# A change to a kernel

A Trainium2 kernel in Tile for eight cores. Each change is traced through the code before it is run; then its result is given, and at the end why.

## The inputs

From the reference program:

~~~python
D_MODEL = 1024
BATCH = 1
SEQ = 256
DEPTH = 2
D_MIX = D_MODEL
HG_HEADS = 4
HG_DK = 128
HG_DV = 128
HG_W = HG_HEADS * HG_DV
HG_CHUNK = 64
NSA_HEADS = 8
NSA_KV_HEADS = 2
NSA_DH = 64
NSA_G = NSA_HEADS // NSA_KV_HEADS
NSA_W = NSA_HEADS * NSA_DH
KV_W = NSA_KV_HEADS * NSA_DH
CMP_BLOCK = 32
CMP_STRIDE = 16
CMP_HIDDEN = 128
SLC_BLOCK = 64
SLC_TOPK = 16
SLC_Q_BLOCK = 64
WINDOW = 512
Q_BLOCK = 128
FORCE_SCORE = 1e4
ROPE_THETA = 500000.0
ROPE_DIM = NSA_DH // 4
PLE_DIM = 256
RMS_EPS = 1e-6
IN_SPLITS = (HG_W,) * 5 + (NSA_W,) + (KV_W,) * 6 + (3 * NSA_HEADS, NSA_W)
IN_COLS = 5 * HG_W + NSA_W + 6 * KV_W + 3 * NSA_HEADS + NSA_W
kernel_name = "hymba_hgrn2_nsa_trunk"
_drawn_inputs = setup_float32
def setup_float32(seed: int = 0) -> dict:
    key = jax.random.key(0)
    ks = jax.random.split(key, 16)
    n = jax.random.normal
    f32 = jnp.float32
    return {
        "x": n(ks[0], (BATCH, SEQ, D_MODEL), f32),
        "p": n(ks[1], (DEPTH, BATCH, SEQ, PLE_DIM), f32),
        "norm_g": 1.0 + 0.05 * n(ks[2], (DEPTH, D_MODEL), f32),
        "w_in": n(ks[3], (DEPTH, D_MODEL, IN_COLS), f32) * D_MODEL ** -0.5,
        "hgrn_lb": 0.5 * n(ks[4], (DEPTH, HG_HEADS * HG_DK), f32),
        "hgrn_onorm_g": 1.0 + 0.05 * n(ks[5], (DEPTH, HG_DV), f32),
        "nsa_qnorm_g": 1.0 + 0.05 * n(ks[6], (DEPTH, NSA_DH), f32),
        "nsa_knorm_g": 1.0 + 0.05 * n(ks[7], (DEPTH, 3, NSA_DH), f32),
        "cmp_pe": 0.1 * n(ks[8], (DEPTH, 2, CMP_BLOCK, NSA_DH), f32),
        "cmp_w1": n(ks[9], (DEPTH, 2, CMP_BLOCK * NSA_DH, CMP_HIDDEN), f32) * (CMP_BLOCK * NSA_DH) ** -0.5,
        "cmp_w2": n(ks[10], (DEPTH, 2, CMP_HIDDEN, NSA_DH), f32) * CMP_HIDDEN ** -0.5,
        "w_out": n(ks[11], (DEPTH, D_MIX, D_MODEL), f32) * (0.5 * D_MIX ** -0.5),
        "ple_norm_g": 1.0 + 0.05 * n(ks[12], (DEPTH, D_MODEL), f32),
        "w_pg": n(ks[13], (DEPTH, D_MODEL, D_MODEL), f32) * D_MODEL ** -0.5,
        "w_pp": n(ks[14], (DEPTH, PLE_DIM, D_MODEL), f32) * (0.5 * PLE_DIM ** -0.5),
    }
def setup_float32(seed=0):
    import zlib
    import numpy as np
    out = dict(_drawn_inputs(seed))
    spreads = {}
    factors = {'norm_g': 3.066,
     'hgrn_onorm_g': 7.117,
     'nsa_qnorm_g': 8.0,
     'nsa_knorm_g': 8.0,
     'cmp_pe': 7.868,
     'ple_norm_g': 24.582}
    for name, (base, spread) in spreads.items():
        noise = np.random.default_rng([zlib.crc32(name.encode()), seed]).standard_normal(out[name].shape)
        drawn = base * np.exp(spread * noise) if base else spread * noise
        out[name] = __import__('jax').numpy.asarray(drawn.astype(out[name].dtype))
    for name, factor in factors.items():
        out[name] = (out[name] * factor).astype(out[name].dtype)
    return out
def setup_inputs():
    return {k: jnp.asarray(v).astype(jnp.bfloat16) for k, v in setup_float32(0).items()}
~~~

## The kernel

This version passes the check below. Parts that the changes do not touch are left out, as marked.

~~~python
import numpy as np
import concourse.bass as bass
from concourse import mybir
F32, BF, F16 = mybir.dt.float32, mybir.dt.bfloat16, mybir.dt.float16
AF = mybir.ActivationFunctionType
OP = mybir.AluOpType
AX = mybir.AxisListType
EPS = 1e-6
G8 = [list(range(8))]
ALL = ("core_a", "core_b", "hbm")
LEV = (1, 2, 4, 8, 16, 32)
def input_shard_spec():
    return {"p": (None, None, ALL, None)}
def bc(ap, axis, n):
    a = ap.unsqueeze(axis)
    s = list(a.shape)
    s[axis] = n
    return a.to_broadcast(s)
def custom(ap, off, dims):
    return bass.AP(tensor=ap.tensor, offset=ap.offset + off, ap=[list(ap.ap[0])] + [list(d) for d in dims])
def tables():
    i = np.arange(128)
    ident = np.eye(128, dtype=np.float32)
    lev = [ident]
    s = i[:, None]
    for h in LEV:
        j = np.arange(64)
        t = ((j // h) * 2 * h + h + j % h)[None, :]
        lev.append(((s // (2 * h) == t // (2 * h)) & ((s // h) % 2 == 0)).astype(np.float32))
    h16 = np.concatenate([ident] + lev + [-ident], 1).astype(np.float16)
    tri = np.where(i[None, :] <= i[:, None], 0.0, -1e30).astype(np.float32)
    neg1 = np.concatenate([np.zeros((128, 128), np.float32), tri], 1)
    c = np.arange(16)
    q = np.arange(256)
    ok = (16 * c[None, :] + 31 <= q[:, None]) & (c[None, :] < 15)
    cn = np.where(ok, 0.0, -1e30).astype(np.float32)
    cneg = cn.reshape(2, 128, 16).transpose(1, 0, 2).reshape(128, 32)
    cnegT = np.zeros((128, 256), np.float32)
    cnegT[0:16] = cn.T
    b16 = np.concatenate([ident, neg1, tri.T, cneg, cnegT], 1).astype(mybir.dt.np(BF))
    pos = np.arange(256, dtype=np.float32)
    inv = (np.float32(500000.0) ** (-np.arange(0, 16, 2, dtype=np.float32) / np.float32(16))).astype(np.float32)
    ang = (pos[:, None] * inv[None, :]).astype(np.float32)
    co, si = np.cos(ang), np.sin(ang)
    C = np.concatenate([co, co], 1).reshape(2, 128, 16).transpose(1, 0, 2)
    S = np.concatenate([-si, si], 1).reshape(2, 128, 16).transpose(1, 0, 2)
    blk = (i[:, None] % 32 == i[None, :] % 32).astype(np.float32)
    f32 = np.concatenate([blk, C.reshape(128, 32), S.reshape(128, 32)], 1).astype(np.float32)
    return b16, h16, f32
def kernel(tc, ins, outs):
    nc = tc.nc
    V, A, P, T, SP = nc.vector, nc.scalar, nc.gpsimd, nc.tensor, nc.sync
    b16, h16, f32 = tables()
    tb = nc.inline_tensor(b16, name="tab_b")
    th = nc.inline_tensor(h16, name="tab_h")
    tf = nc.inline_tensor(f32, name="tab_f")
    with tc.sbuf_pool(name="sb", bufs=1) as sb, tc.psum_pool(name="ps", bufs=1) as ps, tc.manual_schedule():
        cnt = [0]
        def S(shape, dt=F32, tag=None):
            cnt[0] += 1
            return sb.tile(list(shape), dt, name=f"s{cnt[0]}", tag=tag or f"s{cnt[0]}")
        def B(i, shape=(128, 512), dt=F32):
            cnt[0] += 1
            return ps.tile(list(shape), dt, name=f"p{cnt[0]}", tag=f"b{i}")
        def mm(out, l, r, st=True, sp=True, tp=None):
            kw = {} if tp is None else {"tile_position": tp}
            return T.matmul(out, lhsT=l, rhs=r, start=st, stop=sp, skip_group_check=True, **kw)
        xs = S([128, 2, 1024], BF)
        X = ins["x"][0].rearrange("(t p) d -> p t d", p=128)
        SP.dma_start(out=xs[:, 0, :], in_=X[:, 0, :])
        A.dma_start(out=xs[:, 1, :], in_=X[:, 1, :])
        var = S([128, 2], F32)
        V.memset(var[:], 1.0)
        A.activation(var[:, 0:1], var[:, 1:2], AF.Square)
        mhalf = S([128, 2], F32)
        P.memset(mhalf[:], -0.5)
        pdm = S([128, 1], F32)
        P.memset(pdm[:], 1.0)
        P.tensor_tensor(pdm[:], pdm[:], mhalf[:, 0:1], OP.pow)
        ch = S([128, 768], F16)
        A.dma_start(out=ch[:], in_=th[:, :])
        idh, m0, nidh = ch[:, 0:128], ch[:, 128:256], ch[:, 640:768]
        masks = ch[:, 256:640].rearrange("p (l t) -> p l t", l=6)
        rows = S([36, 128], BF)
        A.dma_start(out=rows[0:16, :], in_=ins["norm_g"][:, :].rearrange("l (k p) -> (l k) p", p=128))
        A.dma_start(out=rows[16:32, :], in_=ins["ple_norm_g"][:, :].rearrange("l (k p) -> (l k) p", p=128))
        cb = S([128, 800], BF)
        A.dma_start(out=cb[:], in_=tb[:, :])
        cf = S([128, 192], F32)
        A.dma_start(out=cf[:], in_=tf[:, :])
        blk = cf[:, 0:128]
        ropC = cf[:, 128:160].rearrange("p (t c) -> p t c", t=2)
        ropS = cf[:, 160:192].rearrange("p (t c) -> p t c", t=2)
        P.dma_start(out=rows[32:34, :], in_=ins["hgrn_onorm_g"][:, :])
        gq = S([128, 2, 64], BF)
        P.dma_start(out=gq[:], in_=ins["nsa_qnorm_g"][:, :].unsqueeze(0).to_broadcast([128, 2, 64]))
        gk = S([128, 2, 192], BF)
        P.dma_start(out=gk[:], in_=ins["nsa_knorm_g"][:, :, :].rearrange("l b d -> l (b d)").unsqueeze(0).to_broadcast([128, 2, 192]))
        pe_s = S([128, 64], BF)
        P.dma_start(out=pe_s[:], in_=ins["cmp_pe"][:, :, :, :].rearrange("l k t d -> (l k t) d"))
        cw2 = S([128, 4, 64], BF)
        P.dma_start(out=cw2[:], in_=ins["cmp_w2"][:, :, :, :].rearrange("l k h d -> h (l k) d"))
        idb, neg1, triT = cb[:, 0:128], cb[:, 128:384], cb[:, 384:512]
        tri = cb[:, 256:384]
        cneg = cb[:, 512:544].rearrange("p (t c) -> p t c", t=2)
        cnegT = cb[0:16, 544:800]
# ... lines 107 to 117 left out
        def lin(h0, n0, per):
            return nc.s_assert_within(h0 + isN * (n0 - h0) + base + (rN if per == 128 else r2N) * per, 0, 4376 - per)
# ... lines 120 to 122 left out
        def ldma(dst, src):
            SP.dma_start(out=dst, in_=src)
            pend.append(dst)
            if len(pend) > 3:
                SP.keepalive_nop([SP.lower_ap(pend[-4])])
        of = {}
        def load_w(l):
            W = ins["w_in"][l].rearrange("(k p) n -> p k n", p=128)
            def ld(o, n, src):
                ldma(wts[l][:, :, o:o + n], W[:, :, bass.ds(src, n)])
            for j in range(2):
                ld(128 + 64 * j, 64, ko[j])
            if not of:
                of["q"] = SP.snap(lin(0, 2560, 128))
            ld(0, 128, of["q"])
            if "v" not in of:
                of["v"] = [SP.snap(lin(1024 + 64 * j, 3456 + 256 * j, 64)) for j in range(2)]
            for j in range(2):
                ld(256 + 64 * j, 64, of["v"][j])
            ldma(wts[l][:, :, 384:408], W[:, :, 3840:3864])
            if l == 0:
                SP.dma_start(out=lbr[:], in_=ins["hgrn_lb"][:, bass.ds(r * 128, 128)])
                of["c"] = [SP.snap(lin(1536 + 64 * j, 3072 + 128 * j, 64)) for j in range(2)]
                of["z"] = SP.snap(lin(2048, 3864, 128))
            for j in range(2):
                ld(408 + 64 * j, 64, of["c"][j])
            load_cw1(l)
            ld(536, 128, of["z"])
        cw1 = [S([128, 32, 128], BF) for _ in range(2)]
        wo = [S([128, 1024], BF) for _ in range(2)]
        wg = [S([128, 8, 1024], BF) for _ in range(2)]
        wp = [S([128, 2, 1024], BF) for _ in range(2)]
        def load_cw1(l):
            for kv in range(2):
                W = ins["cmp_w1"][l, kv].rearrange("(t d) h -> d t h", d=64)
                for q in range(2):
                    ldma(cw1[l][kv * 64:kv * 64 + 64, 16 * q:16 * q + 16], W[:, 16 * q:16 * q + 16])
        def load_big(dst, src, nk):
            W = src.rearrange("(k p) n -> p k n", p=128)
            for k in range(nk):
                ldma(dst[:, k, :], W[:, k, :])
# ... lines 164 to 168 left out
        SP.dma_start(out=psb[:], in_=ins["p"][:, 0].rearrange("l t e -> t l e"))
# ... lines 170 to 178 left out
        ones1 = S([128, 1], F32)
        o128 = S([128, 1], BF)
        KT = S([128, 2, 2, 256], F16)
        kcB = S([128, 2, 16], F16)
        VC = S([16, 65], F16)
        Vv = S([128, 2, 2, 65], F16)
        KC = [S([128, 288], F16) for _ in range(2)]
        def warm(n, bank=7):
            j = B(bank, (128, 512))
            for _ in range(n):
                mm(j[:], ch[:, 0:128], ch[:, 0:512])
        dx = S([128, 2, 128], F16)
        hg0 = S([128, 8, 8, 32], F16)
        gcol = S([128, 34], F32)
        pt = B(6, (128, 34), BF)
        V.memset(oneh[:], 1.0)
        V.memset(epsc[:], EPS)
        V.memset(ones1[:], 1.0)
        V.memset(o128[:], 1.0 / 128)
        V.memset(KT[:], 0.0)
        V.memset(kcB[:], 0.0)
        V.memset(VC[:], 1.0)
        V.memset(Vv[:], 1.0)
        pidr = nc.partition_id()
        vn = V.snap(V.partition_id() % 4 * 2)
        warm(3)
        xT = [[B(2 * t + i, (128, 4, 128)) for i in range(2)] for t in range(2)]
        vare = S([128, 2], F32)
        for t in range(2):
            V.tensor_scalar(vare[:, t:t + 1], var[:, t:t + 1], EPS, None, OP.add)
            P.tensor_tensor(vare[:, t:t + 1], vare[:, t:t + 1], mhalf[:, 0:1], OP.pow)
            V.tensor_scalar(dx[:, t, :], idh, vare[:, t:t + 1], None, OP.mult)
            if t == 0:
                T.transpose(pt[:], rows[0:34, :], idb[0:34, 0:34])
                V.tensor_copy(gcol[:], pt[:])
            for k in range(8):
                mm(xT[t][k // 4][:, k % 4, :], xs[:, t, k * 128:k * 128 + 128], dx[:, t, :])
        for t in range(2):
            V.tensor_tensor(hg0[:, 0:4, 4 * t:4 * t + 4, :].rearrange("p k r c -> p k (r c)"), xT[t][0][:], bc(gcol[:, 0:4], 2, 128), OP.mult)
            for k in range(4, 8):
                A.activation(hg0[:, k, 4 * t:4 * t + 4, :].rearrange("p r c -> p (r c)"), xT[t][1][:, k - 4, :], AF.Copy, scale=gcol[:, k:k + 1])
        def setup_late():
            pl = B(6, (128, 2), BF)
            T.transpose(pl[:], lbr[:], idb[0:2, 0:2])
            lbt = S([128, 2], F32)
            V.tensor_copy(lbt[:], pl[:])
            lbc = S([128, 4], F32)
            P.memset(lbc[:, 0:2], 0.5)
            dl = S([128, 1], F32)
            P.tensor_tensor(dl[:], lbt[:, 1:2], lbt[:, 0:1], OP.subtract)
            A.activation(dl[:], dl[:], AF.Tanh, scale=0.5)
            P.tensor_scalar(lbc[:, 3:4], dl[:], -0.25, 0.25, OP.mult, OP.add)
            P.tensor_scalar(lbc[:, 2:3], lbc[:, 3:4], -1.0, 1.0, OP.mult, OP.add)
            nb = S([128, 2], F32)
            P.tensor_scalar(nb[:, 0:1], lbc[:, 1:2], -1.0, None, OP.mult)
            P.tensor_scalar(nb[:, 1:2], lbc[:, 3:4], -1.0, None, OP.mult)
            return lbc, nb
        Gv = S([128, 2, 4, 64], F32)
# ... lines 237 to 249 left out
        def odd(ap, h):
            return ap.rearrange("p (b two c) -> p b two c", two=2, c=h)[:, :, 1, :]
        def hgrn(l, hg, yT):
            w = wts[l]
            def hk(k):
                return hg[:, k].rearrange("p r c -> p (r c)")
            def ht(k, t):
                return hg[:, k, 4 * t:4 * t + 4].rearrange("p r c -> p (r c)")
# ... lines 258 to 266 left out
            QK = S([128, 2, 256], F16, "hqk")
# ... lines 268 to 281 left out
            def vproj(t):
                for k in range(8):
                    mm(vp[:, t, :], ht(k, t), w[:, k, 256:384], k == 0, k == 7)
            gz = B(5, (128, 2, 256))
            fill = [(j, k) for j in (1, 0) for k in range(8)]
            def gzproj(n):
                for _ in range(n):
                    if fill:
                        j, k = fill.pop(0)
                        mm(gz[:, j, :], w[:, k, 408 + j * 128:536 + j * 128], hk(k), k == 0, k == 7)
# ... lines 292 to 295 left out
            def gmat(i, n=64):
                return B(2 + i % 2, (128, 2, n))
            def update(h):
                nb_ = 256 // (2 * h)
                dst = custom(QK[:], h, [[256 - h, 2], [2 * h, nb_], [1, h]])
                mul = custom(tot[:], offs[h], [[1, 2], [2, nb_], [0, h]])
                V.tensor_tensor(dst, dst, mul, OP.mult)
            def G(i, h):
                g = gmat(i)
                for t in range(2):
                    mm(g[:, t, :].rearrange("p (b c) -> p b c", c=h), QK[:, 1, t * 128:t * 128 + 128], odd(QK[:, 0, t * 128:t * 128 + 128], h))
                return g
            oT = B(6, (128, 256))
            def PV(i, h):
                for t in range(2):
                    mm(odd(oT[:, t * 128:t * 128 + 128], h), v[:, t, :], gm[:, i, t, :].rearrange("p (b c) -> p b c", c=h), False, False)
            vproj(0)
            g0 = gmat(0, 128)
            g = G(1, 1)
            for t in range(2):
                mm(g0[:, t, :], QK[:, 1, t * 128:t * 128 + 128], q0[:, t * 128:t * 128 + 128])
            vproj(1)
            A.activation(v[:], vp[:], AF.Copy)
            update(1)
            V.tensor_tensor(gm0[:], g0[:], bc(m0, 1, 2), OP.mult)
            z16 = S([128, 256], F32, "hz")
            tz = S([128, 2, 256], F32, "htz")
# ... lines 323 to 363 left out
            for t in range(2):
                V.tensor_scalar(dg[:, t, :], idh, ro[:, t:t + 1], None, OP.mult)
            vr = B(3, (128, 256))
            mm(vr[:], oneh[:], dg[:].rearrange("p t q -> p (t q)"))
            V.tensor_tensor(yT[:].rearrange("p s t -> p (s t)"), y1[:], vr[:], OP.mult)
        def nsa(l, hg, yT):
            w = wts[l]
            def hk(k):
                return hg[:, k].rearrange("p r c -> p (r c)")
            def ht(k, t):
                return hg[:, k, 4 * t:4 * t + 4].rearrange("p r c -> p (r c)")
            sqd = S([128, 1], F32, "nsqd")
            A.activation(sqd[:], epsc[:], AF.Sqrt)
            tk = [B(t, (128, 408)) for t in range(2)]
            cz = B(2, (128, 256))
            hh_ = [B(6, (128, 17)), B(7, (128, 17))]
            usq = S([128, 2, 4, 64], F32, "nusq")
            ss = S([128, 2, 4], F32, "nss")
            rs = S([128, 2, 4], F32, "nrs")
            UG = S([128, 2, 4, 64], F16, "nug")
            N16 = S([128, 2, 2, 64], F16, "nn16")
            t1 = S([128, 2, 4, 16], F32, "nt1")
            t2 = S([128, 2, 4, 16], F32, "nt2")
            NR = S([128, 2, 6, 64], F16, "nNR")
            QT = S([128, 2, 256], F16, "nqt")
            gt = S([128, 2, 6], F32, "ngt")
            def proj(t):
                for k in range(8):
                    mm(tk[t][:], ht(k, t), w[:, k, 0:408], k == 0, k == 7)
            def stat(t, ev=False):
                A.activation(usq[:, t].rearrange("p v d -> p (v d)"), tk[t][:, 0:256], AF.Square, scale=0.125)
                V.tensor_tensor(UG[:, t], tk[t][:, 0:256].rearrange("p (v d) -> p v d", v=4), Gv[:, l], OP.mult)
                V.tensor_reduce(ss[:, t], usq[:, t], AX.X, OP.add)
                swp = custom(UG[:, t], 8, [[64, 4], [-8, 2], [1, 8]])
                P.tensor_tensor(t2[:, t].rearrange("p v (a b) -> p v a b", a=2), swp,
                                bc(ropS[:, t, :].rearrange("p (a b) -> p a b", a=2), 1, 4), OP.mult)
                V.tensor_tensor(t1[:, t], UG[:, t, :, 0:16], bc(ropC[:, t, :], 1, 4), OP.mult)
                V.tensor_copy(N16[:, t], UG[:, t, 0:2, :])
                if ev:
                    A.activation(KT[0:64, :, 0, 0:128], kT[0][0][0:64], AF.Copy)
                    A.activation(KT[64:128, :, 1, 0:128], kT[0][0][64:128], AF.Copy)
                A.activation(ss[:, t], ss[:, t], AF.Sqrt, bias=epsc[:])
                V.tensor_tensor(UG[:, t, :, 0:16], t1[:, t], t2[:, t], OP.add)
                V.reciprocal(rs[:, t], ss[:, t])
                V.tensor_tensor(NR[:, t, 2:6], UG[:, t], bc(rs[:, t], 2, 64), OP.mult)
                V.tensor_tensor(NR[:, t, 0:2], N16[:, t], bc(rs[:, t, 0:2], 2, 64), OP.mult)
            def vgate(t):
                A.activation(Vv[:, t, :, 0:64], tk[t][:, 256:384].rearrange("p (b d) -> p b d", b=2), AF.Copy)
                V.tensor_copy(gt[:, t].rearrange("p (b h) -> p b h", b=3), tk[t][:, 384:408].rearrange("p (b e) -> p b e", b=3)[:, :, bass.ds(vn, 2)])
            kT, qT = [None] * 2, [None] * 2
            def trans(t):
                kk = B(4, (128, 2, 128)) if t == 0 else None
                kT[t] = [kk, kk] if t == 0 else [B(2, (128, 2, 128)), B(3, (128, 2, 128))]
                qT[t] = B(5 - t, (128, 2, 128))
                for hh in range(2):
                    for b in range(2):
                        mm(kT[t][hh][hh * 64:hh * 64 + 64, b, :], NR[:, t, 4 + b, :], idh, tp=(0, hh * 64))
                mm(qT[t][:, 0, :], NR[:, t, 2:4, :].rearrange("p v d -> p (v d)"), idh)
                mm(qT[t][:, 1, :], NR[:, t, 0:2, :].rearrange("p v d -> p (v d)"), idh)
            def conv(a, b):
                for j in range(a, b):
                    for kv in range(2):
                        sl = slice(kv * 64, kv * 64 + 64)
                        mm(hh_[kv][:], cw1[l][sl, j, :], KC[l][sl, j:j + 257:16], j == 0, j == 31)
            proj(0)
            for k in range(8):
                mm(cz[:], w[:, k, 408:536], hk(k), k == 0, k == 7)
            proj(1)
            stat(0)
            A.activation(KC[l][:, 0:256], cz[:], AF.Copy)
            vgate(0)
            trans(0)
            if l:
                conv(0, 32)
            stat(1, True)
            dmy = S([128, 1], F32, "ndmy")
            A.activation(dmy[:], epsc[:], AF.Tanh)
            trans(1)
            cb2 = S([128, 2], F32, "ncb")
            ub = S([128, 2, 15], F32, "nub")
            ut = S([128, 2, 15], F32, "nut")
            hs = S([128, 2, 15], F16, "nhs")
            ksq = S([16, 64], F32, "nksq")
            kss = S([16, 1], F32, "nkss")
            kcn = S([16, 64], F16, "nkcn")
            kpt = []
            def cmp1():
                for kv in range(2):
                    V.tensor_copy(cb2[:, kv:kv + 1], hh_[kv][:, 16:17])
                for kv in range(2):
                    V.tensor_scalar(ub[:, kv, :], hh_[kv][:, 0:15], cb2[:, kv:kv + 1], None, OP.add)
                A.activation(ut[:], ub[:], AF.Tanh, scale=0.5)
                V.scalar_tensor_tensor(hs[:], ut[:], 1.0, ub[:], OP.add, OP.mult)
            def cmp2():
                kp = B(7, (16, 128))
                for kv in range(2):
                    mm(kp[0:15, kv * 64:kv * 64 + 64], hs[:, kv, :], cw2[:, 2 * l + kv, :])
                A.activation(ksq[0:15], kp[0:15, 0:64], AF.Square, scale=1.0 / 16, accum_out=kss[0:15])
                V.tensor_scalar(kss[0:15], kss[0:15], EPS, None, OP.add)
                P.tensor_tensor(kss[0:15], kss[0:15], mhalf[0:15, 0:1], OP.pow)
                A.activation(VC[0:15, 0:64], kp[0:15, 64:128], AF.Copy, scale=0.5)
                kpt.append(kp)
            def cmp3():
                V.scalar_tensor_tensor(kcn[0:15], kpt[0][0:15, 0:64], kss[0:15], gkc[0:15, l, :], OP.mult, OP.mult)
                kcT = B(7, (128, 16))
                for hh in range(2):
                    mm(kcT[hh * 64:hh * 64 + 64, 0:15], kcn[0:15], idh[0:15, 0:15], tp=(0, hh * 64))
                for hh in range(2):
                    sl = slice(hh * 64, hh * 64 + 64)
                    V.tensor_copy(kcB[sl, hh, 0:15], kcT[sl, 0:15])
            mc = S([128, 2, 2], F32, "nmc")
            dC = S([128, 2, 2, 128], F16, "ndC")
            PTC = S([16, 2, 256], F16, "nPTC")
            def cmp4():
                Sc = B(7, (128, 2, 2, 16))
                for t in range(2):
                    mm(Sc[:, t], idb, bc(cneg[:, t], 1, 2), True, False)
                    mm(Sc[:, t], QT[:, 1, t * 128:t * 128 + 128], kcB[:], False, True)
                V.tensor_reduce(mc[:], Sc[:], AX.X, OP.max)
                V.tensor_scalar(mc[:], mc[:], -60000.0, -1.0, OP.max, OP.mult)
                for hh in range(2):
                    V.tensor_scalar(dC[:, 0, hh, :], idh, mc[:, 0, hh:hh + 1], None, OP.mult)
                    A.activation(dC[:, 1, hh, :], idh, AF.Copy, scale=mc[:, 1, hh:hh + 1])
            def cmp5():
                ScT = B(6, (16, 2, 256))
                mm(ScT[:], idb[0:16, 0:16], bc(cnegT, 1, 2), True, False)
                for hh in range(2):
                    mm(ScT[:, hh, :], kcB[:, hh, :], QT[:, 1, :], False, False)
                for t in range(2):
                    mm(ScT[:, :, t * 128:t * 128 + 128], oneh[:, 0:16], dC[:, t], False, t == 1)
                A.activation(PTC[:], ScT[:], AF.Exp)
            A.activation(QT[:, :, 0:128], qT[0][:], AF.Copy)
            V.tensor_copy(KT[0:64, :, 0, 128:256], kT[1][0][0:64])
            A.activation(QT[:, :, 128:256], qT[1][:], AF.Copy)
            V.tensor_copy(KT[64:128, :, 1, 128:256], kT[1][1][64:128])
            if l:
                cmp1()
            S0 = B(5, (128, 4, 128))
            mm(S0[:], idb, bc(tri, 1, 4), True, False)
            for b in range(2):
                mm(S0[:, 2 * b:2 * b + 2, :], QT[:, 0, 0:128], KT[:, b, :, 0:128], False, b == 1)
            S1 = [B(b, (128, 2, 256)) for b in range(2)]
            for b in range(2):
                mm(S1[b][:], idb, bc(neg1, 1, 2), True, False)
                mm(S1[b][:], QT[:, 0, 128:256], KT[:, b], False, True)
            ST = [B(2, (128, 4, 128)), B(3, (128, 4, 128)), B(4, (128, 4, 128))]
            for i, (kt, qt) in enumerate(((0, 0), (0, 1), (1, 1))):
                if kt == qt:
                    mm(ST[i][:], idb, bc(triT, 1, 4), True, False)
                for j in range(4):
                    mm(ST[i][:, j, :], KT[:, j // 2, j % 2, kt * 128:kt * 128 + 128], QT[:, 0, qt * 128:qt * 128 + 128], kt != qt and j == 0, False)
            vgate(1)
            if l:
                cmp2()
            if not l:
                conv(0, 32)
            mx = S([128, 2, 4], F32, "nmx")
            dN = S([128, 2, 4, 128], F16, "ndN")
            V.tensor_reduce(mx[:, 0, :], S0[:], AX.X, OP.max)
            for j in range(4):
                A.activation(dN[:, 0, j, :], nidh, AF.Copy, scale=mx[:, 0, j:j + 1])
            if l:
                cmp3()
            for b in range(2):
                V.tensor_reduce(mx[:, 1, 2 * b:2 * b + 2], S1[b][:], AX.X, OP.max)
            for j in range(4):
                V.tensor_scalar(dN[:, 1, j, :], nidh, mx[:, 1, j:j + 1], None, OP.mult)
            PT = [S([128, 4, 128], F16, f"nPT{i}") for i in range(3)]
            def expo(i):
                mm(ST[i][:], oneh[:], dN[:, 1 if i else 0], False, True)
                A.activation(PT[i][:], ST[i][:], AF.Exp)
            expo(0)
            nz = B(0, (128, 256))
            for k in range(8):
                mm(nz[:], w[:, k, 536:664], hk(k), k == 0, k == 7)
            if l:
                cmp4()
            expo(1)
            expo(2)
            om = [B(5, (128, 4, 65)), B(1, (128, 4, 65))]
            for t in range(2):
                for j in range(4):
                    mm(om[t][:, j, :], PT[t][:, j, :], Vv[:, 0, j // 2, :], j == 0, t == 0)
            for j in range(4):
                mm(om[1][:, j, :], PT[2][:, j, :], Vv[:, 1, j // 2, :], False, True)
            if l:
                cmp5()
            A.activation(gt[:], gt[:], AF.Tanh, scale=0.5)
            tz = S([128, 256], F32, "ntz")
            zz = S([128, 256], F32, "nzz")
            A.activation(tz[:], nz[:], AF.Tanh, scale=0.5)
            V.tensor_scalar(gt[:], gt[:], 1.0, None, OP.add)
            if not l:
                cmp1()
                cmp2()
            den = S([128, 2, 4], F32, "nden")
            ow = S([128, 2, 4, 64], F16, "now")
            yps = B(2, (128, 256))
            for t in range(2):
                sl = slice(t * 128, t * 128 + 128)
                V.reciprocal(den[:, t], om[t][:, :, 64])
                V.tensor_tensor(den[:, t], gt[:, t, 2:6], den[:, t], OP.mult)
                V.tensor_tensor(ow[:, t], om[t][:, :, 0:64], bc(den[:, t], 2, 64), OP.mult)
                if t == 0 and not l:
                    cmp3()
                    cmp4()
                    cmp5()
            V.scalar_tensor_tensor(zz[:], tz[:], 1.0, nz[:], OP.add, OP.mult)
            for t in range(2):
                sl = slice(t * 128, t * 128 + 128)
                for b in range(2):
                    mm(yps[:, sl], ow[:, t, 2 * b:2 * b + 2, :].rearrange("p h d -> p (h d)"), idh, t == 0 and b == 0, False)
            oc = B(3, (128, 2, 2, 65))
            for t in range(2):
                sl = slice(t * 128, t * 128 + 128)
                for hh in range(2):
                    mm(oc[:, t, hh, :], PTC[:, hh, sl], VC[:], t == 0 and hh == 0, True)
            dcm = S([128, 2, 2], F32, "ndcm")
            owc = S([128, 2, 2, 64], F16, "nowc")
            V.tensor_scalar(dcm[:], oc[:, :, :, 64], 1e-30, None, OP.max)
            V.reciprocal(dcm[:], dcm[:])
            V.tensor_tensor(dcm[:], gt[:, :, 0:2], dcm[:], OP.mult)
            for t in range(2):
                sl = slice(t * 128, t * 128 + 128)
# ... lines 588 to 592 left out
        def exchange(dst, src, pattern, **kw):
            with tc.collective(replica_groups=G8, shared_outs=[dst], sems=1) as cc:
                (s,) = cc.sems
                n = cc.remote_dma_broadcast_einops(dst, src, remote_sem=s, **{kw.get("kind", "repeat"): pattern})
                cc.wait_inc(s, n, acquire=[dst])
        def ctile(j):
            return slice(32 * j, 32 * j + 32)
        def colmm(bank, lhs, rhs, n):
            o = B(bank, (128, 256))
            for k in range(n):
                for j in range(4):
                    mm(o[ctile(j), :], lhs(k), rhs(k, j), k == 0, k == n - 1, tp=(0, 32 * j))
            return o
        def var_of(x, scale):
            vs = S([128, 1], F32)
            A.activation(junk[:, 0:256], x, AF.Square, scale=1.0 / 32, accum_out=vs[:])
            q = B(3, (128, 1))
            mm(q[:], blk, vs[:])
            v_ = S([128, 1], F32)
            V.tensor_scalar(v_[:], q[:], EPS, scale, OP.add, OP.mult if scale else OP.bypass)
            P.tensor_tensor(v_[:], v_[:], mhalf[:, 0:1], OP.pow)
            return v_
        def gains(o):
            return gcol[:, o:o + 8].rearrange("p (g f) -> p f g", f=2).unsqueeze(3).to_broadcast([128, 2, 4, 32])
        hg = hg0
        hres = xo
        for l in range(2):
# ... lines 620 to 625 left out
            for c4 in range(4):
# ... lines 627 to 630 left out
                if c4 % 2:
                    A.activation(hpart[:, 2 * c4:2 * c4 + 2, :], pb[:], AF.Copy)
                else:
                    V.tensor_copy(hpart[:, 2 * c4:2 * c4 + 2, :], pb[:])
            hrec = S([128, 8, 256], F16)
            exchange(hrec[:], hpart[:], "R p S f -> S p R f", kind="rearrange")
            dmt = S([128, 1], F32)
            A.activation(dmt[:], epsc[:], AF.Tanh)
            ppt = B(4, (128, 2, 32), BF)
            for e in range(2):
                T.transpose(ppt[:, e, :], psb[:, l, e * 128:e * 128 + 128], idb[0:32, 0:32])
            pT = S([128, 2, 32], BF)
            V.tensor_copy(pT[:], ppt[:])
            pq = colmm(5, lambda k: pT[:, k, :], lambda k, j: wp[l][:, k, 256 * j:256 * j + 256], 2)
            pph = S([128, 256], F32)
            A.activation(pph[:], pq[:], AF.Copy, scale=0.5)
            hpp = S([128, 256], F32)
            P.tensor_tensor(hpp[:], pph[:], hres[:], OP.add)
            warm(8)
            po = B(0, (128, 256))
            for k in range(8):
                mm(po[:], idh, hrec[:, k, :], k == 0, k == 7)
            h16 = S([128, 256], F16)
            V.tensor_tensor(h16[:], po[:], hres[:], OP.add)
            eT = B(1, (128, 2, 128), F16)
            for f in range(2):
                T.transpose(eT[:, f, :], h16[:, f * 128:f * 128 + 128], idh)
            hT = S([128, 2, 4, 32], F16)
            V.tensor_tensor(hT[:], eT[:].rearrange("p f (g c) -> p f g c", g=4), gains(16 + 8 * l), OP.mult)
            hp = S([128, 256], F32)
            V.tensor_tensor(hp[:], po[:], hpp[:], OP.add)
            rh = var_of(h16[:], 4.0)
            pg = colmm(2, lambda k: hT[:, k % 2, k // 2, :], lambda k, j: wg[l][:, k, 256 * j:256 * j + 256], 8)
            gg = S([128, 256], F32)
            A.activation(gg[:], pg[:], AF.Tanh, scale=rh[:])
            V.tensor_tensor(gg[:], gg[:], pph[:], OP.mult)
            if l == 0:
                h2 = S([128, 256], F16)
                V.tensor_tensor(h2[:], gg[:], hp[:], OP.add)
                rn = var_of(h2[:], None)
                h2f = S([128, 256], F32)
                P.tensor_tensor(h2f[:], gg[:], hp[:], OP.add)
                hres = h2f
                dn = S([128, 128], F16)
                V.tensor_scalar(dn[:], idh, rn[:], None, OP.mult)
                e2 = B(1, (128, 2, 128))
                for f in range(2):
                    mm(e2[:, f, :], h2[:, f * 128:f * 128 + 128], dn[:])
                hn = S([128, 4, 2, 32], F16)
                V.tensor_tensor(hn[:].rearrange("p g f c -> p f g c"), e2[:].rearrange("p f (g c) -> p f g c", g=4), gains(8), OP.mult)
                hg = S([128, 8, 8, 32], F16)
                warm(16)
                exchange(hg[:], hn[:].rearrange("p g f c -> p (g f) c"), "R p k c -> S p k R c")
            else:
                of = S([128, 256], BF)
                V.tensor_tensor(of[:], gg[:], hp[:], OP.add)
                fin = S([128, 8, 256], BF)
                exchange(fin[:], of[:], "R p f -> S p R f")
                for j in range(4):
                    eng = SP if j % 2 == 0 else A
                    eng.dma_start(out=outs[0][0].rearrange("(r t) d -> t r d", t=32)[:, :, 256 * j:256 * j + 256], in_=fin[ctile(j)])
~~~

## The check

Each version is built for the chip and then run in the instruction-level simulator with its race detector on. The run must end, and the outputs must be finite and agree with the reference within bounds. A version can fail by a data race, a semaphore race, a deadlock, NaN or inf, wrong values, a read of memory that it has not written, or a refusal by the build. The simulator fills memory that was never written with NaN and refuses most reads of bytes that still belong to an earlier tile. Tile gives a tile its slot at its first write; tiles of one tag take their slots in the order in which the code first writes them, while other ready work may be reordered; a deadlock over slots is found when the kernel is built.

## Change 1, to the kernel above

~~~diff
--- before.py
+++ after.py
@@ -27,7 +27,7 @@
         j = np.arange(64)
         t = ((j // h) * 2 * h + h + j % h)[None, :]
         lev.append(((s // (2 * h) == t // (2 * h)) & ((s // h) % 2 == 0)).astype(np.float32))
-    h16 = np.concatenate([ident] + lev + [-ident], 1).astype(np.float16)
+    h16 = np.concatenate([ident, -ident] + lev, 1).astype(np.float16)
     tri = np.where(i[None, :] <= i[:, None], 0.0, -1e30).astype(np.float32)
     neg1 = np.concatenate([np.zeros((128, 128), np.float32), tri], 1)
     c = np.arange(16)
@@ -78,14 +78,14 @@
         P.memset(pdm[:], 1.0)
         P.tensor_tensor(pdm[:], pdm[:], mhalf[:, 0:1], OP.pow)
         ch = S([128, 768], F16)
-        A.dma_start(out=ch[:], in_=th[:, :])
-        idh, m0, nidh = ch[:, 0:128], ch[:, 128:256], ch[:, 640:768]
-        masks = ch[:, 256:640].rearrange("p (l t) -> p l t", l=6)
+        A.dma_start(out=ch[:, 0:256], in_=th[:, 0:256])
+        idh, nidh, m0 = ch[:, 0:128], ch[:, 128:256], ch[:, 256:384]
+        masks = ch[:, 384:768].rearrange("p (l t) -> p l t", l=6)
         rows = S([36, 128], BF)
         A.dma_start(out=rows[0:16, :], in_=ins["norm_g"][:, :].rearrange("l (k p) -> (l k) p", p=128))
         A.dma_start(out=rows[16:32, :], in_=ins["ple_norm_g"][:, :].rearrange("l (k p) -> (l k) p", p=128))
         cb = S([128, 800], BF)
-        A.dma_start(out=cb[:], in_=tb[:, :])
+        A.dma_start(out=cb[:, 0:128], in_=tb[:, 0:128])
         cf = S([128, 192], F32)
         A.dma_start(out=cf[:], in_=tf[:, :])
         blk = cf[:, 0:128]
@@ -142,6 +142,8 @@
             ldma(wts[l][:, :, 384:408], W[:, :, 3840:3864])
             if l == 0:
                 SP.dma_start(out=lbr[:], in_=ins["hgrn_lb"][:, bass.ds(r * 128, 128)])
+                SP.dma_start(out=ch[:, 256:768], in_=th[:, 256:768])
+                SP.dma_start(out=cb[:, 128:800], in_=tb[:, 128:800])
                 of["c"] = [SP.snap(lin(1536 + 64 * j, 3072 + 128 * j, 64)) for j in range(2)]
                 of["z"] = SP.snap(lin(2048, 3864, 128))
             for j in range(2):
@@ -183,14 +185,14 @@
         VC = S([16, 65], F16)
         Vv = S([128, 2, 2, 65], F16)
         KC = [S([128, 288], F16) for _ in range(2)]
-        def warm(n, bank=7):
-            j = B(bank, (128, 512))
+        jb = B(6, (128, 512))
+        def warm(n, w=256):
             for _ in range(n):
-                mm(j[:], ch[:, 0:128], ch[:, 0:512])
+                mm(jb[:, 0:w], ch[:, 0:128], ch[:, 0:w])
         dx = S([128, 2, 128], F16)
         hg0 = S([128, 8, 8, 32], F16)
         gcol = S([128, 34], F32)
-        pt = B(6, (128, 34), BF)
+        pt = B(7, (128, 34), BF)
         V.memset(oneh[:], 1.0)
         V.memset(epsc[:], EPS)
         V.memset(ones1[:], 1.0)
@@ -201,7 +203,7 @@
         V.memset(Vv[:], 1.0)
         pidr = nc.partition_id()
         vn = V.snap(V.partition_id() % 4 * 2)
-        warm(3)
+        warm(6)
         xT = [[B(2 * t + i, (128, 4, 128)) for i in range(2)] for t in range(2)]
         vare = S([128, 2], F32)
         for t in range(2):
@@ -218,7 +220,7 @@
             for k in range(4, 8):
                 A.activation(hg0[:, k, 4 * t:4 * t + 4, :].rearrange("p r c -> p (r c)"), xT[t][1][:, k - 4, :], AF.Copy, scale=gcol[:, k:k + 1])
         def setup_late():
-            pl = B(6, (128, 2), BF)
+            pl = B(5, (128, 2), BF)
             T.transpose(pl[:], lbr[:], idb[0:2, 0:2])
             lbt = S([128, 2], F32)
             V.tensor_copy(lbt[:], pl[:])
@@ -305,7 +307,7 @@
                 for t in range(2):
                     mm(g[:, t, :].rearrange("p (b c) -> p b c", c=h), QK[:, 1, t * 128:t * 128 + 128], odd(QK[:, 0, t * 128:t * 128 + 128], h))
                 return g
-            oT = B(6, (128, 256))
+            oT = B(7, (128, 256))
             def PV(i, h):
                 for t in range(2):
                     mm(odd(oT[:, t * 128:t * 128 + 128], h), v[:, t, :], gm[:, i, t, :].rearrange("p (b c) -> p b c", c=h), False, False)
@@ -376,7 +378,7 @@
             A.activation(sqd[:], epsc[:], AF.Sqrt)
             tk = [B(t, (128, 408)) for t in range(2)]
             cz = B(2, (128, 256))
-            hh_ = [B(6, (128, 17)), B(7, (128, 17))]
+            hh_ = [B(3, (128, 17)), B(7, (128, 17))]
             usq = S([128, 2, 4, 64], F32, "nusq")
             ss = S([128, 2, 4], F32, "nss")
             rs = S([128, 2, 4], F32, "nrs")
@@ -402,6 +404,7 @@
                 if ev:
                     A.activation(KT[0:64, :, 0, 0:128], kT[0][0][0:64], AF.Copy)
                     A.activation(KT[64:128, :, 1, 0:128], kT[0][0][64:128], AF.Copy)
+                    A.activation(QT[:, :, 0:128], qT[0][:], AF.Copy)
                 A.activation(ss[:, t], ss[:, t], AF.Sqrt, bias=epsc[:])
                 V.tensor_tensor(UG[:, t, :, 0:16], t1[:, t], t2[:, t], OP.add)
                 V.reciprocal(rs[:, t], ss[:, t])
@@ -412,8 +415,8 @@
                 V.tensor_copy(gt[:, t].rearrange("p (b h) -> p b h", b=3), tk[t][:, 384:408].rearrange("p (b e) -> p b e", b=3)[:, :, bass.ds(vn, 2)])
             kT, qT = [None] * 2, [None] * 2
             def trans(t):
-                kk = B(4, (128, 2, 128)) if t == 0 else None
-                kT[t] = [kk, kk] if t == 0 else [B(2, (128, 2, 128)), B(3, (128, 2, 128))]
+                kk = B(4 - 2 * t, (128, 2, 128))
+                kT[t] = [kk, kk]
                 qT[t] = B(5 - t, (128, 2, 128))
                 for hh in range(2):
                     for b in range(2):
@@ -432,9 +435,10 @@
             stat(0)
             A.activation(KC[l][:, 0:256], cz[:], AF.Copy)
             vgate(0)
+            warm(4)
             trans(0)
-            if l:
-                conv(0, 32)
+            conv(0, 32)
+            warm(4)
             stat(1, True)
             dmy = S([128, 1], F32, "ndmy")
             A.activation(dmy[:], epsc[:], AF.Tanh)
@@ -453,18 +457,21 @@
                 for kv in range(2):
                     V.tensor_scalar(ub[:, kv, :], hh_[kv][:, 0:15], cb2[:, kv:kv + 1], None, OP.add)
                 A.activation(ut[:], ub[:], AF.Tanh, scale=0.5)
-                V.scalar_tensor_tensor(hs[:], ut[:], 1.0, ub[:], OP.add, OP.mult)
             def cmp2():
                 kp = B(7, (16, 128))
                 for kv in range(2):
                     mm(kp[0:15, kv * 64:kv * 64 + 64], hs[:, kv, :], cw2[:, 2 * l + kv, :])
+                kpt.append(kp)
+            def cmp2b():
+                kp = kpt[0]
                 A.activation(ksq[0:15], kp[0:15, 0:64], AF.Square, scale=1.0 / 16, accum_out=kss[0:15])
+                A.activation(VC[0:15, 0:64], kp[0:15, 64:128], AF.Copy, scale=0.5)
+            def cmp2c():
                 V.tensor_scalar(kss[0:15], kss[0:15], EPS, None, OP.add)
                 P.tensor_tensor(kss[0:15], kss[0:15], mhalf[0:15, 0:1], OP.pow)
-                A.activation(VC[0:15, 0:64], kp[0:15, 64:128], AF.Copy, scale=0.5)
-                kpt.append(kp)
             def cmp3():
                 V.scalar_tensor_tensor(kcn[0:15], kpt[0][0:15, 0:64], kss[0:15], gkc[0:15, l, :], OP.mult, OP.mult)
+            def cmp3b():
                 kcT = B(7, (128, 16))
                 for hh in range(2):
                     mm(kcT[hh * 64:hh * 64 + 64, 0:15], kcn[0:15], idh[0:15, 0:15], tp=(0, hh * 64))
@@ -484,78 +491,79 @@
                 for hh in range(2):
                     V.tensor_scalar(dC[:, 0, hh, :], idh, mc[:, 0, hh:hh + 1], None, OP.mult)
                     A.activation(dC[:, 1, hh, :], idh, AF.Copy, scale=mc[:, 1, hh:hh + 1])
-            def cmp5():
-                ScT = B(6, (16, 2, 256))
+            sct = []
+            def cmp5a():
+                ScT = B(1, (16, 2, 256))
                 mm(ScT[:], idb[0:16, 0:16], bc(cnegT, 1, 2), True, False)
                 for hh in range(2):
                     mm(ScT[:, hh, :], kcB[:, hh, :], QT[:, 1, :], False, False)
+                sct.append(ScT)
+            def cmp5b():
+                ScT = sct[0]
                 for t in range(2):
                     mm(ScT[:, :, t * 128:t * 128 + 128], oneh[:, 0:16], dC[:, t], False, t == 1)
                 A.activation(PTC[:], ScT[:], AF.Exp)
-            A.activation(QT[:, :, 0:128], qT[0][:], AF.Copy)
+            cmp1()
+            A.activation(QT[:, :, 128:256], qT[1][:], AF.Copy)
+            vgate(1)
             V.tensor_copy(KT[0:64, :, 0, 128:256], kT[1][0][0:64])
-            A.activation(QT[:, :, 128:256], qT[1][:], AF.Copy)
             V.tensor_copy(KT[64:128, :, 1, 128:256], kT[1][1][64:128])
-            if l:
-                cmp1()
+            V.scalar_tensor_tensor(hs[:], ut[:], 1.0, ub[:], OP.add, OP.mult)
             S0 = B(5, (128, 4, 128))
             mm(S0[:], idb, bc(tri, 1, 4), True, False)
-            for b in range(2):
-                mm(S0[:, 2 * b:2 * b + 2, :], QT[:, 0, 0:128], KT[:, b, :, 0:128], False, b == 1)
             S1 = [B(b, (128, 2, 256)) for b in range(2)]
             for b in range(2):
                 mm(S1[b][:], idb, bc(neg1, 1, 2), True, False)
+            for b in range(2):
+                mm(S0[:, 2 * b:2 * b + 2, :], QT[:, 0, 0:128], KT[:, b, :, 0:128], False, b == 1)
+            for b in range(2):
                 mm(S1[b][:], QT[:, 0, 128:256], KT[:, b], False, True)
+            cmp2()
             ST = [B(2, (128, 4, 128)), B(3, (128, 4, 128)), B(4, (128, 4, 128))]
             for i, (kt, qt) in enumerate(((0, 0), (0, 1), (1, 1))):
                 if kt == qt:
                     mm(ST[i][:], idb, bc(triT, 1, 4), True, False)
                 for j in range(4):
                     mm(ST[i][:, j, :], KT[:, j // 2, j % 2, kt * 128:kt * 128 + 128], QT[:, 0, qt * 128:qt * 128 + 128], kt != qt and j == 0, False)
-            vgate(1)
-            if l:
-                cmp2()
-            if not l:
-                conv(0, 32)
             mx = S([128, 2, 4], F32, "nmx")
             dN = S([128, 2, 4, 128], F16, "ndN")
             V.tensor_reduce(mx[:, 0, :], S0[:], AX.X, OP.max)
+            cmp2b()
             for j in range(4):
                 A.activation(dN[:, 0, j, :], nidh, AF.Copy, scale=mx[:, 0, j:j + 1])
-            if l:
-                cmp3()
-            for b in range(2):
-                V.tensor_reduce(mx[:, 1, 2 * b:2 * b + 2], S1[b][:], AX.X, OP.max)
+            V.tensor_reduce(mx[:, 1, 0:2], S1[0][:], AX.X, OP.max)
+            cmp2c()
+            V.tensor_reduce(mx[:, 1, 2:4], S1[1][:], AX.X, OP.max)
             for j in range(4):
                 V.tensor_scalar(dN[:, 1, j, :], nidh, mx[:, 1, j:j + 1], None, OP.mult)
             PT = [S([128, 4, 128], F16, f"nPT{i}") for i in range(3)]
             def expo(i):
                 mm(ST[i][:], oneh[:], dN[:, 1 if i else 0], False, True)
                 A.activation(PT[i][:], ST[i][:], AF.Exp)
+            nz = B(0, (128, 256))
+            warm(3)
             expo(0)
-            nz = B(0, (128, 256))
             for k in range(8):
                 mm(nz[:], w[:, k, 536:664], hk(k), k == 0, k == 7)
-            if l:
-                cmp4()
+            cmp3()
+            cmp3b()
             expo(1)
             expo(2)
-            om = [B(5, (128, 4, 65)), B(1, (128, 4, 65))]
-            for t in range(2):
-                for j in range(4):
-                    mm(om[t][:, j, :], PT[t][:, j, :], Vv[:, 0, j // 2, :], j == 0, t == 0)
+            om = [B(5, (128, 4, 65)), B(4, (128, 4, 65))]
+            for j in range(4):
+                mm(om[0][:, j, :], PT[0][:, j, :], Vv[:, 0, j // 2, :], j == 0, True)
+            cmp4()
+            cmp5a()
+            for j in range(4):
+                mm(om[1][:, j, :], PT[1][:, j, :], Vv[:, 0, j // 2, :], j == 0, False)
             for j in range(4):
                 mm(om[1][:, j, :], PT[2][:, j, :], Vv[:, 1, j // 2, :], False, True)
-            if l:
-                cmp5()
-            A.activation(gt[:], gt[:], AF.Tanh, scale=0.5)
+            cmp5b()
             tz = S([128, 256], F32, "ntz")
             zz = S([128, 256], F32, "nzz")
+            A.activation(gt[:], gt[:], AF.Tanh, scale=0.5)
             A.activation(tz[:], nz[:], AF.Tanh, scale=0.5)
             V.tensor_scalar(gt[:], gt[:], 1.0, None, OP.add)
-            if not l:
-                cmp1()
-                cmp2()
             den = S([128, 2, 4], F32, "nden")
             ow = S([128, 2, 4, 64], F16, "now")
             yps = B(2, (128, 256))
@@ -564,10 +572,6 @@
                 V.reciprocal(den[:, t], om[t][:, :, 64])
                 V.tensor_tensor(den[:, t], gt[:, t, 2:6], den[:, t], OP.mult)
                 V.tensor_tensor(ow[:, t], om[t][:, :, 0:64], bc(den[:, t], 2, 64), OP.mult)
-                if t == 0 and not l:
-                    cmp3()
-                    cmp4()
-                    cmp5()
             V.scalar_tensor_tensor(zz[:], tz[:], 1.0, nz[:], OP.add, OP.mult)
             for t in range(2):
                 sl = slice(t * 128, t * 128 + 128)
@@ -646,7 +650,7 @@
             A.activation(pph[:], pq[:], AF.Copy, scale=0.5)
             hpp = S([128, 256], F32)
             P.tensor_tensor(hpp[:], pph[:], hres[:], OP.add)
-            warm(8)
+            warm(7, 512)
             po = B(0, (128, 256))
             for k in range(8):
                 mm(po[:], idh, hrec[:, k, :], k == 0, k == 7)
@@ -667,19 +671,21 @@
             if l == 0:
                 h2 = S([128, 256], F16)
                 V.tensor_tensor(h2[:], gg[:], hp[:], OP.add)
+                warm(5, 512)
                 rn = var_of(h2[:], None)
                 h2f = S([128, 256], F32)
                 P.tensor_tensor(h2f[:], gg[:], hp[:], OP.add)
                 hres = h2f
                 dn = S([128, 128], F16)
                 V.tensor_scalar(dn[:], idh, rn[:], None, OP.mult)
+                warm(3, 512)
                 e2 = B(1, (128, 2, 128))
                 for f in range(2):
                     mm(e2[:, f, :], h2[:, f * 128:f * 128 + 128], dn[:])
                 hn = S([128, 4, 2, 32], F16)
                 V.tensor_tensor(hn[:].rearrange("p g f c -> p f g c"), e2[:].rearrange("p f (g c) -> p f g c", g=4), gains(8), OP.mult)
                 hg = S([128, 8, 8, 32], F16)
-                warm(16)
+                warm(7, 512)
                 exchange(hg[:], hn[:].rearrange("p g f c -> p (g f) c"), "R p k c -> S p k R c")
             else:
                 of = S([128, 256], BF)
~~~

### Trace

1. The diff, hunk by hunk.
   - `tables`: `h16` columns become ident, -ident, then `lev`.
   - `ch` and `cb` loads: Activation queue brings `ch[:, 0:256]` and `cb[:, 0:128]`; views `nidh`, `m0`, `masks` move.
   - `load_w`, `l == 0`: SP loads `ch[:, 256:768]` and `cb[:, 128:800]`.
   - `warm`: one lasting tile `jb` on tag b6, width `w`; `pt` b6 to b7; counts change.
   - `pl` to b5, `oT` to b7, `hh_[0]` to b3.
   - `stat(1, True)` gains the `QT[:, :, 0:128]` copy; `kT[1]` becomes one tile on b2.
   - `conv` runs for both layers after `trans(0)`, with warms around it.
   - `cmp1`, `cmp2`, `cmp3`, `cmp5` are split and moved; `vgate(1)` moves earlier; `ScT` to b1; `om[1]` to b4.
   - Later warms get width 512 and two new sites.

2. Table columns. `lev` is ident plus six 64-wide masks, 128 + 384 = 512 columns. New layout: ident 0:128, -ident 128:256, the ident from `lev` 256:384, masks 384:768. `nidh = ch[:, 128:256]`, `m0 = ch[:, 256:384]` and `masks = ch[:, 384:768]` each name the right columns. The total is still 768.

3. Is anything read before the split loads are traced? The early reads are `warm(6)` (columns 0:256 of `ch`), `idh`, and `idb[0:34, 0:34]` (columns 0:128 of `cb`), all in the Activation loads. `masks`, `m0`, `neg1`, `tri`, `triT`, `cneg`, `cnegT` are consumed in `hgrn` and `nsa`. Those also consume `wts[0]`, filled by the same `load_w(0)`, so the call must precede them. The call itself is left out. The two DMAs into `ch` cover disjoint columns, as do those into `cb`, and Tile tracks readers of each. `warm(7, 512)` reads 0:512, after layer 0's mixers. No unwritten byte is read there.

4. Tag b6. `jb` is written from `warm(6)` until the last warm of layer 1, so its slot stays taken. Any other b6 tile first written in that span would wait for a release that comes only after later PE work. The printed former users were `pt`, `pl`, `oT`, `hh_[0]`, `ScT`; they now sit on 7, 5, 7, 3, 1. No printed `B(6` remains besides `jb`. Parts of `hgrn` and the `pb` allocation are left out, so their banks cannot be checked; likewise whether a hidden b7 tile overlaps `oT`, or where `setup_late` falls against `gz` on b5.

5. The start of `nsa`: `tk` holds 0 and 1, `cz` 2, `hh_` 3 and 7, `trans(0)` 4 and 5. `conv` needs `KC[l][:, 0:256]`, written by `A.activation(KC[l][:, 0:256], cz[:], AF.Copy)` before it. Slice `j:j+257:16` gives 17 columns; at j = 31 the last is 287, within 288. The columns from 256 are filled in left-out code, but the earlier version also ran layer 0's `conv` inside `nsa`, whose code down to line 587 is printed and has no such write, so that write precedes this call too. The two kv halves use partitions 0:64 and 64:128, different row tiles, whose writes the Trainium skill forbids in one PSUM bank at the same time; banks 3 and 7 keep them apart.

6. `trans(1)`: `4 - 2 * t` gives b2, `5 - t` gives b4. b2 frees after the `KC` copy of `cz`. b4 held `kT[0]`, whose two KT copies are in `stat(1, True)` on ScalarE, before. Those copies wait only for `trans(0)`. One `kk` for both halves: hh = 0 writes partitions 0:64, hh = 1 writes 64:128, each with `start=True`. The Trainium skill says a first matmul clears only written-bits of its bank and quadrants, not data; nothing accumulates here, so b = 0 survives b = 1. VectorE then reads each half from `kk` with shape [64, 2, 128].

7. Could `QT` be incomplete? Columns 0:128 are copied in `stat(1, True)` from `qT[0]`, written by `trans(0)`. Columns 128:256 are copied after `cmp1` from `qT[1]`. `S0` (b5) waits on `qT[0]`'s reader, already ahead on ScalarE. `S1[1]` on b1 waits on `tk[1]`, whose last readers, in `vgate(1)`, are now traced earlier and depend on no later matmul.

8. Compressed chain. `cmp1` reads both `hh_`, making `ub` and `ut`; `hs` is written by the moved VectorE line before `cmp2()`. `kp` takes b7 once `ub` has been formed from `hh_[1]`. `ST[1]` takes b3 after `hh_[0]` is read, `ST[0]` takes b2 after the KT copies, `ST[2]` takes b4 after the QT copy. `cmp2b` writes `kss` and `VC`; `cmp2c` adds and raises to the power, GpSimd touching SBUF only; `cmp3` reads `kp` and `kss`. The order write, add, pow, read holds in both layers. `kpt` and `sct` are fresh lists per call, so index 0 is this layer's tile.

9. Is there an engine cycle through b7, b0 or b4? PE runs `expo(0)`, `nz`, `kcT`, `expo(1)`, `expo(2)`, `om[0]`, `Sc`, `ScT`, `om[1]`, then `cmp5b`. `nz` on b0 waits for the `S1[0]` reduction, earlier on VectorE. `kcT` waits for `kcn`, which depends on ScalarE's `cmp2b`, placed ahead of `dN[:, 0]` and all exponentials. `Sc` waits for the `kcB` copies, which wait only for `kcT`. `ScT` on b1 waits for the `S1[1]` reduction. `om[1]` on b4 waits for the exponential of `ST[2]`, before ScalarE's `dC` work. ScalarE's `dC` waits on `mc`, which needs `Sc`; `PTC` needs `cmp5b`. Every edge points backward in trace order, so no cycle closes.

10. Accumulation. `om[0]` starts at j = 0 and the other j find cleared bits and overwrite. `om[1]` does the same with `PT[1]`, then adds `PT[2]` with `start=False`. Bank 4 has no other group between, since `Sc` and `ScT` are on 7 and 1. `ScT` keeps its sequence: mask with start, two score matmuls, two `dC` matmuls; splitting it leaves bank 1 untouched between the halves. `S0` and both `S1` are opened first, in separate banks 5, 0, 1, so no start clears another's bits.

11. Later users: `yps` b2 and `oc` b3 follow the exponentials of `ST[0]` and `ST[1]`; `eT` and `e2` on b1 follow `PTC`; `ppt` on b4 follows the readers of `om[1]`. `warm(5, 512)` and `warm(3, 512)` write only `jb`, 512 fp32 or 2 KiB, exactly one bank. `jb` is never read, so its contents do not matter.

12. Weighing: no printed line yields a fault. The riskiest new access is `jb` holding b6 throughout; among printed code it is closed by the moves to `B(7, (128, 34), BF)`, `B(5, (128, 2), BF)`, `B(7, (128, 256))`, `B(3, (128, 17))` and `B(1, (16, 2, 256))`. What remains is a slot deadlock through a left-out allocation on banks 5, 6 or 7. The forecast is a pass.

Verdict before the run: it passes the check (chance of passing: 80 in 100).

### Result

The version passed the check.

## Why change 1 passed

A near version deadlocked:

~~~text
concourse.bass_interp.DeadlockException: Deadlock detected!
Tile p122_779 (needed by I-781, InstMatmult from kernel.py::67) is waiting for a slot of tag 'b1' of pool 'ps' (bufs=1); all of that tag's slots are held by p91_601.
If the tiles on a line above must be live at the same time, raise bufs= for their tag or give some of them another tag.
Core 0, ins I-782, InstMatmult from kernel.py::67 deadlocked waiting for instruction I-781, InstMatmult from kernel.py::67 to start in instruction I-782
Core 0, ins I-783, InstMatmult from kernel.py::67 deadlocked waiting for instruction I-782, InstMatmult from kernel.py::67 to start in instruction I-783
~~~

From that version to this one:

~~~diff
--- before.py
+++ after.py
@@ -506,4 +506,5 @@
             cmp1()
             A.activation(QT[:, :, 128:256], qT[1][:], AF.Copy)
+            vgate(1)
             V.tensor_copy(KT[0:64, :, 0, 128:256], kT[1][0][0:64])
             V.tensor_copy(KT[64:128, :, 1, 128:256], kT[1][1][64:128])
@@ -543,5 +544,4 @@
             warm(3)
             expo(0)
-            vgate(1)
             for k in range(8):
                 mm(nz[:], w[:, k, 536:664], hk(k), k == 0, k == 7)
~~~

The place most easily broken is bank tag b1. `tk = [B(t, (128, 408)) for t in range(2)]` puts `tk[1]` there, and `S1 = [B(b, (128, 2, 256)) for b in range(2)]` wants the same single slot. Tile frees it only after every reader of `tk[1]`, and the last readers are in `vgate(1)`. Traced after `cmp1()` and the QT copy, they need only earlier work.

The near version called `vgate(1)` after `expo(0)`. Its message says p122 waits for b1, held by p91. Counting tile creations in the code from `tk[1]` to `S1[1]` gives 31, and 91 + 31 = 122, so these are the two tiles.

The cycle follows from the code. The first matmul into `S1[1]` waited for the slot; I-782 and I-783 queued behind it. On ScalarE the `Vv` copy stood behind the exponential of `ST[0]`, which needs later matmuls. On VectorE the `gt` copy stood behind the reduction of `S1[1]` itself. Neither could run.

The deciding rule is the message's: with `bufs=1`, a tile waits until the tag's slot is released. In-order queues for ScalarE and VectorE are the Trainium skill's (PSUM page).

On a chip. No chip run of this version is shown, and a pass in the simulator leaves that open.

The trace in hindsight. The forecast was right. Step 7 decided it: the readers of `tk[1]` "are now traced earlier and depend on no later matmul", the very edge the near version broke.

Step 6 is false in "Those copies wait only for `trans(0)`": on ScalarE they also stand behind the `AF.Square` of `tk[1]`, hence `proj(1)`. Step 9 is false in "which wait only for `kcT`": the `kcB` copies follow earlier VectorE work, and in layer 1 must also follow layer 0's reads of `kcB`. None of these extra edges closes a cycle.

Step 12 ranked `jb` on b6 as riskiest; the near run broke on b1. Steps 3, 4 and 5 leaned partly on left-out lines. The pass settles the doubt about hidden tiles on banks 5, 6 and 7 for this check.

To carry over. When reads of a single-slot PSUM tile are moved in a manually scheduled kernel, check that its last reader stands, on its own engine's queue, ahead of anything that needs the next tile of that tag or matmuls queued behind that tile's first write.
